# A change to a kernel

A Trainium2 kernel in raw Bass. Each change is traced through the code before it is run; then its result is given, and at the end why.

## The inputs

From the reference program:

~~~python
D_MODEL = 1024
BATCH = 1
SEQ = 256
DEPTH = 1
CTX_LEN = 256
GRID_W = 64
D_FOURIER = D_MODEL // 2
FOURIER_GROUPS = 4
FOURIER_GROUP_DIM = D_FOURIER // FOURIER_GROUPS
D_REC = D_MODEL - D_FOURIER
REC_HEADS = 4
REC_HEAD_DIM = D_REC // REC_HEADS
CHUNK = 64
SUB_CHUNK = 16
N_EXPERTS = 16
EC_CAPACITY_FACTOR = 2
D_EXPERT = 2816
NORM_EPS = 1e-6
D_IN = D_FOURIER + 5 * D_REC
N_ADA = 6
HEAD_DIM = 64
N_ATTN_HEADS = (D_MODEL // 2) // HEAD_DIM
ATTN_WIDTH = N_ATTN_HEADS * HEAD_DIM
MOBA_BLOCK = 256
MOBA_TOPK = 3
Q_CHUNK = 128
SGU_WIDTH = D_MODEL // 2
N_SGU_GROUPS = 8
SGU_GROUP_DIM = SGU_WIDTH // N_SGU_GROUPS
SGU_CHUNK = 128
D_FF = 4 * D_MODEL
N_MOD = 6
IN_WIDTH = 3 * ATTN_WIDTH + 2 * SGU_WIDTH + 2 * D_MODEL
EPS = 1e-6
_first_inputs = second_inputs
_narrow_inputs = second_inputs
DEPTH_3 = 2
N_ATT_HEADS = 8
ATT_WIDTH = N_ATT_HEADS * HEAD_DIM
N_CONV_GROUPS = 8
CONV_WIDTH = 512
MIX_WIDTH = ATT_WIDTH + CONV_WIDTH
IN_COLS = 4 * ATT_WIDTH + 4 * CONV_WIDTH
def setup_inputs(seed=0):
    out = dict(first_inputs(seed))
    for name, value in second_inputs(seed + 1).items():
        if name != "x":
            out[name + "_2"] = value
    for name, value in third_inputs(seed + 2).items():
        if name != "x":
            out[name + "_3"] = value
    return out
def setup_inputs(seed=0):
    import zlib
    import numpy as np
    out = dict(_drawn_inputs(seed))
    spreads = {}
    factors = {'ctx': 2.885,
     'c_ctx': 3.389,
     'g_mix': 4.074,
     'lb_logits': 3.625,
     'g_rec': 7.449,
     'g_ffn': 3.747,
     'b_ada_3': 8.0,
     'pre_norm_g_3': 7.95,
     'rel_bias_3': 8.0,
     'post_norm_g_3': 8.0}
    for name, (base, spread) in spreads.items():
        noise = np.random.default_rng([zlib.crc32(name.encode()), seed]).standard_normal(out[name].shape)
        drawn = base * np.exp(spread * noise) if base else spread * noise
        out[name] = jnp.asarray(drawn.astype(out[name].dtype))
    for name, factor in factors.items():
        out[name] = (out[name] * factor).astype(out[name].dtype)
    return out
~~~

## The kernel

This version passes the check below. Parts that the changes do not touch are left out, as marked.

~~~python
from contextlib import ExitStack
import numpy as np
import concourse.bass as bass
from concourse import mybir
F32 = mybir.dt.float32
F32R = mybir.dt.float32r
I32 = mybir.dt.int32
ALU = mybir.AluOpType
ACT = mybir.ActivationFunctionType
AX_X = mybir.AxisListType.X
P = 128
T = 256
NT = T // P
D = 1024
KD = D // P
EPS = 1e-6
HEADS = 4
EXPERTS = 16
SLOTS = 2 * T // EXPERTS
F_EXP = 2816
CG = 4
FJ = F_EXP // CG
FC = F_EXP // P
# ... lines 24 to 27 left out
WCOL = 384
UNIT = KD * WCOL
RING = 4
HI = 4
ADA_PASS = 3072
ADA_J = ADA_PASS // CG
EXP_UNITS = 24
LEVELS = 8
# ... lines 36 to 46 left out
CCOL = {}
_at = 0
for _n, _k in CONSTS:
    CCOL[_n] = (_at, _k)
    _at += _k
NCONST = _at
def constants():
    out = np.zeros((P, NCONST), np.float32)
    def put(name, a):
        at, k = CCOL[name]
        out[:, at:at + k] = np.asarray(a).reshape(P, k)
    i = np.arange(P)
    t = np.arange(T)
    put("ident", np.eye(P))
    put("ones", np.ones((P, P)))
    ang = 2 * np.pi * (np.outer(i, i) % P) / P
    put("dft_feat", np.concatenate([np.cos(ang), np.sin(ang)], 1))
# ... lines 64 to 67 left out
    put("causal", np.where(t[None, :] <= t[:, None], 0.0, NEG).reshape(NT, P, T).transpose(1, 0, 2))
    put("tri", (i[:, None] <= i[None, :]).astype(np.float32))
    put("slots", np.broadcast_to(np.arange(1, SLOTS + 1), (P, SLOTS)))
    lv = np.zeros((P, LEVELS, P))
    for n in range(LEVELS - 1):
# ... lines 73 to 75 left out
    lv[:, LEVELS - 1] = np.eye(P)
    put("levels", lv)
    off = np.arange(-(T - 1), T)
    n = np.abs(off)
    large = 8 + (np.log(np.maximum(n, 1).astype(np.float32) / np.float32(8)) / np.float32(np.log(128.0))
                 * np.float32(8)).astype(np.int32)
    bucket = np.where(off > 0, 16, 0) + np.where(n < 8, n, np.minimum(large, 15))
    count = sum(((n <= w // 2) & (n % d == 0)).astype(int) for w, d in ((128, 1), (512, 4), (2048, 16)))
    offsets = np.zeros((33, 512), np.float32)
# ... lines 85 to 96 stand in the diff
TAIL = 1
PAIRS = ATT // 2
IN3_ORDER = (0, 1, 2, 3, 4, 5, 6, 8, 9, 7, 10)
OUT3_ORDER = (0, 1, 2, 4, 5, 6, 7, 3)
UCOL = T + 2
class Plan:
    def __init__(self):
        self.n = 0
        self.ready = {}
        self.fill = [0] * SLOTS_ALL
        self.last = [None] * SLOTS_ALL
        self.before = {}
        self.where = {}
        self.used = {}
        self.counts = {"unit_used": 0, "ada_used": 0}
        self.turn = 0
# ... lines 113 to 115 left out
    def unit(self, dmas=1, by="unit_used", at=None):
        u = self.n
        self.n += 1
        if at is None:
            at = CYCLE[self.turn % RING]
            self.turn += 1
        self.where[u], self.before[u], self.last[at] = at, self.last[at], u
        self.fill[at] += 16 * dmas
        self.ready[u] = self.fill[at]
        self.counts[by] += 1
        self.used[u] = by, self.counts[by]
        return u
# ... lines 128 to 139 left out
    def dense(self, cols, kinds, turned=(), after=lambda i: None, flips=(), spare=(), order=None, pieces_of=None):
# ... lines 141 to 149 left out
        for n, k, inside in [pieces[i] for i in order or range(len(pieces))]:
# ... lines 151 to 166 left out
            if len(units) == 1:
                for it, bank in zip(items[1:], spare):
# ... lines 169 to 185 left out
def build(nc, inp, scratch, out):
    plan = Plan()
    ada = [[plan.unit() for _ in range(KD)]]
    ada.append([])
    def ada_after(i):
        if i < KD:
            ada[1].append(plan.unit())
# ... lines 193 to 203 stand in the diff
    for c0 in range(0, D, WCOL):
        w = min(WCOL, D - c0)
        u = plan.unit(2)
        ns = range(c0 // P, (c0 + w) // P)
        proj2.append(dict(u=u, c0=c0, w=w, items=[
            plan.block(u, n == ns[-1] and s == 1, n=n, col=n * P - c0, src=s) for s in (0, 1) for n in ns]))
    out2 = plan.dense(D, lambda n: ["merged"])
    ff1 = plan.dense(FF, lambda n: ["lat"], spare=(6, 7))
    ff2 = []
    for c0 in range(0, D, WCOL):
        w = min(WCOL, D - c0)
        us = []
        for _ in range(FF // D):
            us.append(plan.unit())
            if len(ada[5]) < KD:
                ada[5].append(plan.unit())
        ns = range(c0 // P, (c0 + w) // P)
        at = []
        for u in us:
            at.append([])
            for n in ns:
                if u == us[-1]:
                    it = plan.block(u, n == ns[-1], n=n, col=n * P - c0)
                    at[-1].append((it, plan.split(u, n * P - c0, w, it["done"])))
                else:
                    at[-1].append((None, plan.split(u, n * P - c0, w, plan.step(u, n == ns[-1]))))
        ff2.append(dict(us=us, c0=c0, w=w, at=at, items=[it for it, _ in at[-1]]))
    in3, out3 = [], []
    for _ in range(LAYERS3):
        in3.append(plan.dense(FF, lambda n: ["lat"], flips=[(FLIP_AT, "v")], spare=(6, 7), order=IN3_ORDER))
        out3.append(plan.dense(D, lambda n: ["cat"]))
    starts = {"in1": in1[0]["items"][0]["s"], "out1": out1[0]["items"][0]["s"], "in2": in2[0]["items"][0]["s"],
              "out2": out2[0]["items"][0]["s"], "ff1": ff1[0]["items"][0]["s"], "end": len(plan.splits)}
    ctx = ExitStack()
    with ctx:
        sems = {}
        def S(name):
            if name not in sems:
                sems[name] = ctx.enter_context(nc.semaphore(name))
            return sems[name]
        w_ready = [S(f"w_ready{i}") for i in range(SLOTS_ALL)]
        def sb(name, shape, dt=F32):
# ... lines 246 to 249 left out
        with nc.sbuf_tensor("w_hi_raw", [P, HI * KD * P], F32) as w_raw_t:
            w_raw = w_raw_t[:]
# ... lines 252 to 254 left out
        const = sb("const", [P, NCONST])
# ... lines 256 to 260 left out
        rs = sb("rs", [P, HEADS * T])
# ... lines 262 to 265 left out
        tail = sb("tail", [P, 776 + 1024])
# ... lines 267 to 276 left out
        u_lo = arena_parts("u_lo", 6 * 1024, KD * UCOL)
        arena = sb("arena", [P, 26 * 1024 + 64])
        ps = ctx.enter_context(nc.psum_tensor("ps", [P, 8, 512], F32))
        def ar(at, *shape):
            n = 1
            for s in shape:
                n *= s
            a = arena[:, at:at + n]
            if len(shape) == 2:
                a = a.rearrange("p (a b) -> p a b", a=shape[0])
            if len(shape) == 3:
                a = a.rearrange("p (a b c) -> p a b c", a=shape[0], b=shape[1])
            return a
        def C(name):
            at, k = CCOL[name]
            return const[:, at:at + k]
        ident, ones = C("ident"), C("ones")
        def V(name, n=0, k=1):
            return vec[:, VCOL[name] + n:VCOL[name] + n + k]
        K1 = 1024
        SQ = ar(0, KD, T)
# ... lines 298 to 305 left out
        U = ar(18 * K1, HEADS, T)
        Q = ar(19 * K1, HEADS, T)
        VT = ar(20 * K1, NT, 512)
        VC = ar(21 * K1, NT, 512)
        SG = ar(22 * K1, HEADS, T)
# ... lines 311 to 314 left out
        DFT = ar(2 * K1, NT, HEADS, T)
        QG = ar(0, 8, T)
        AT = ar(6 * K1, NT, HEADS, T)
        KT = ar(8 * K1, NT, 8, P)
        S0 = ar(14 * K1, 8, P)
        ROOTS = ar(0, NT * HEADS, P)
# ... lines 321 to 341 stand in the diff
        RELB = ar(22 * K1 + 512, ATT, P // ATT)
        OFFS = ar(25 * K1 + 512, 512)
# ... lines 344 to 350 stand in the diff
        UA = ar(9 * K1, 4, T)
        VS = ar(10 * K1, NT, 512)
        GA = ar(11 * K1, KD, T)
        GB = ar(13 * K1, KD, T)
# ... lines 355 to 383 left out
        R = rs[:, 0:UCOL]
        R_FIRST = rs[:, 512:512 + T]
        SUM2 = rs[:, 768:768 + T]
# ... lines 387 to 389 left out
        def slot(u, *shape, of=None):
            n = 1
            for s in shape:
                n *= s
            a = SLOT[plan.where[u]][:, 0:n] if of is None else of[:, plan.where[u], 0:n]
            if len(shape) == 2:
                return a.rearrange("p (a b) -> p a b", a=shape[0])
# ... lines 397 to 408 stand in the diff
            def load(u, dst, src):
                if plan.before[u] is not None:
                    name, n = plan.used[plan.before[u]]
                    sp.wait_ge(S(name), n)
                sp.dma_start(dst, src).then_inc(w_ready[plan.where[u]], 16)
            def load_ada(p, which=range(KD)):
                w, h = [(inp["w_ada"][0], 0), (inp["w_ada"][0], 1), (inp["w_ada_2"][0], 0),
                        (inp["w_ada_2"][0], 1), (inp["w_ada_3"][0], 0), (inp["w_ada_3"][1], 0)][p]
                for kc in which:
                    u = ada[p][kc]
                    load(u, slot(u, ADA_PASS), w[kc * P:(kc + 1) * P, h * ADA_PASS:(h + 1) * ADA_PASS])
# ... lines 420 to 424 left out
            sp.dma_start(X[:], inp["xT"]).then_inc(S("x_in"), 16)
            sp.dma_start(vec[:], inp["vec"]).then_inc(S("vec_in"), 16)
            sp.dma_start(const[:, 0:2 * P], inp["const"][:, 0:2 * P]).then_inc(S("small_in"), 16)
            sp.dma_start(CTX, inp["ctxT"]).then_inc(S("x_in"), 16)
            sp.dma_start(REL[0:33, :], inp["rel"]).then_inc(S("rel_in"), 16)
            sp.dma_start(OFFS[0:33, :], inp["offsets"]).then_inc(S("rel_in"), 16)
            load_ada(0)
            def after_in1(i):
                if i < KD:
                    load_ada(1, [i])
                if i == 2:
                    sp.dma_start(const[:, 2 * P:], inp["const"][:, 2 * P:]).then_inc(S("const_in"), 16)
                    sp.dma_start(WF, inp["w_fourier"][0].rearrange("g c d -> c g d")).then_inc(S("late_in"), 16)
                    sp.dma_start(WR[:], inp["w_router"][0].rearrange("(k p) e -> p k e", p=P)).then_inc(S("late_in"), 16)
            load_dense(in1, inp["w_in"][0], after_in1)
            for p in (2, 3):
                load_ada(p)
            load_dense(out1, inp["w_out"][0])
# ... lines 443 to 445 left out
            def load_expert(i):
                e, k = divmod(i, EXP_UNITS)
                if k < 16:
                    load(exp0 + i, slot(exp0 + i, F_EXP), (gate if k < 8 else up)[e, :, k % 8, :])
                else:
                    c0 = 3 * (k - 16)
                    c1 = min(c0 + 3, FC)
                    load(exp0 + i, slot(exp0 + i, (c1 - c0) * D), down[e, :, c0 * D:c1 * D])
# ... lines 454 to 471 stand in the diff
            sp.wait_ge(S(used_by[0]), used_by[1])
            view = inp["w_in_2"][0].rearrange("(k p) n -> p k n", p=P)
            for it in first["items"]:
                c = it["col"]
                sp.dma_start(slot(first["u"], KD, first["w"])[:, :, c:c + P],
                             view[:, :, first["c0"] + c:first["c0"] + c + P]).then_inc(S(plan.splits[it["s"]]["landed"]), 16)
# ... lines 478 to 486 left out
            v = inp["w_ff2_2"][0].rearrange("(b k p) n -> b p k n", b=FF // D, p=P)
            for i, g in enumerate(ff2):
                for b, u in enumerate(g["us"]):
                    load(u, slot(u, KD, g["w"]), v[b, :, :, g["c0"]:g["c0"] + g["w"]])
                    load_ada(5, range(KD)[4 * i + b:4 * i + b + 1])
# ... lines 492 to 494 left out
            for c in range(0, KD, 2):
                sp.wait_ge(S("x_final"), c + 2)
                sp.dma_start(out[:, c:c + 2, :], X[:, c:c + 2, :]).then_inc(S("stored"), 16)
            sp.wait_ge(S("stored"), 16 * KD // 2)
        @block.tensor
        def _(pe):
            def unit_ready(u):
                pe.wait_ge(w_ready[plan.where[u]], plan.ready[u])
            def count(ins, name):
                ins.then_inc(S(name), 1)
            def ada_unit(p, kc):
                u = ada[p][kc]
                unit_ready(u)
                if kc == 0 and p > 0:
                    pe.wait_ge(S("rows_out"), p)
                for i in range(2):
                    for j in range(CG):
                        at = ADA_J * j + ADA_J // 2 * i
                        m = pe.matmul(ps[32 * j:32 * j + 32, 6 + i, 0:ADA_J // 2], conds[:, kc, :],
                                      slot(u, ADA_PASS)[:, at:at + ADA_J // 2], start=(kc == 0),
                                      stop=(kc == KD - 1), skip_group_check=True)
                count(m, "unit_used")
            def turn(p):
                pe.wait_ge(S("rows_out"), p + 1)
                if p > 0:
                    pe.wait_ge(S("mod_ready"), p)
# ... lines 521 to 610 left out
            def raised_dense(units, two):
                def each(k, i):
# ... lines 613 to 640 left out
            pe.wait_ge(S("mod_ready"), 1)
# ... lines 642 to 649 left out
            def fill(k):
                for _ in range(k):
                    if todo:
                        p, kc = todo.pop(0)
# ... lines 654 to 684 left out
            for n in range(LEVELS):
                if n >= 1:
                    pe.wait_ge(S("qk_ready"), n)
                    pe.wait_ge(S("level_out"), n)
                base = 2 * ((n + 1) % 2)
                if n < LEVELS - 1:
                    mm = 1 << n
                    for t in range(NT):
                        for h in range(HEADS):
# ... lines 694 to 699 left out
                else:
                    for h in range(HEADS):
# ... lines 702 to 705 left out
                count(m, "level")
                if 2 <= n < 6:
# ... lines 708 to 711 left out
                    for g in range(4):
                        m = pe.transpose(ps[:, 5, P * g:P * g + P],
                                         KGC[:, 4 * (i % 2) + g, P * (i // 2):P * (i // 2) + P], ident)
                    count(m, "kt")
                if n >= 6:
# ... lines 717 to 724 left out
                    count(m, "s0")
                fill(2 if n < LEVELS - 1 else 0)
            pe.wait_ge(S("level_out"), LEVELS + 1)
            pe.wait_ge(S("s0_out"), 2)
            for h in range(HEADS):
                for t in range(NT):
# ... lines 731 to 750 stand in the diff
                for t in range(NT):
                    m = pe.matmul(ps[:, 4 + t, 0:16], H[:, k, P * t:P * t + P], WR[:, k, :],
                                  start=(k == 0), stop=(k == KD - 1))
            count(m, "logits")
            for t in range(NT):
                for k in range(KD):
                    m = pe.transpose(ps[:, 2 * t + k // 4, P * (k % 4):P * (k % 4) + P], H[:, k, P * t:P * t + P], ident)
            count(m, "h_turned")
            pe.wait_ge(S("aff"), 1)
# ... lines 760 to 766 stand in the diff
                m = pe.transpose(ps[:, 5, 16 * t:16 * t + 16], POS[0:16, P * t:P * t + P], ident[0:16, 0:16])
            count(m, "pos_turned")
            ada_unit(4, 6)
            pe.wait_ge(S("sel"), 1)
            pe.wait_ge(S("h_tok"), 4)
            for c in range(KD):
                for t in range(NT):
                    m = pe.matmul(ps[:, 3, SLOTS * c:SLOTS * c + SLOTS], HTOK[:, t, P * c:P * c + P], SEL[:, t, 0, :],
# ... lines 775 to 810 stand in the diff
                    s = plan.where[exp0 + k]
                    pe.wait_ge(w_ready[s], e * (16 * EXP_UNITS // SLOTS_ALL) + plan.ready[exp0 + k])
                    for i in range(2):
                        for j in range(CG):
                            at = FJ * j + FJ // 2 * i
                            m = pe.matmul(ps[32 * j:32 * j + 32, 2 * (k // 8) + i, 0:FJ // 2], XCUR[:, k % 8, :],
                                          SLOT[s][:, at:at + FJ // 2], start=(k % 8 == 0), stop=(k % 8 == 7),
                                          skip_group_check=True)
                    count(m, "unit_used")
                    each(k)
                pe.wait_ge(S("hid_t"), e + 1)
                pe.wait_ge(S("acc_done"), e + 1)
                for k in range(16, EXP_UNITS):
                    s = plan.where[exp0 + k]
                    pe.wait_ge(w_ready[s], e * (16 * EXP_UNITS // SLOTS_ALL) + plan.ready[exp0 + k])
                    c0 = 3 * (k - 16)
                    for c in range(c0, min(c0 + 3, FC)):
                        for j in range(CG):
                            at = D * (c - c0) + T * j
# ... lines 830 to 835 stand in the diff
                    for j in range(CG):
                        m = pe.matmul(ps[:, 4 + j, T * i:T * i + T], YE[32 * j:32 * j + 32, P * i:P * i + P],
                                      PGCUR[32 * j:32 * j + 32, :], start=True, stop=True)
# ... lines 839 to 846 stand in the diff
                for _ in range(QKV):
                    next(rest)
                def scores(c):
                    n = heads_done[0] + 2 * c
# ... lines 851 to 858 left out
                    count(m, "scores")
                def turn_probs(h):
# ... lines 861 to 864 left out
                    for kt in range(NT):
                        for t in range(NT):
                            m = pe.transpose(ps[:, 6, T * kt + P * t:T * kt + P * t + P],
                                             SC[:, n % 2, T * t + P * kt:T * t + P * kt + P], ident)
                    count(m, "pt")
                def values(c):
# ... lines 871 to 876 left out
                    for kt in range(NT):
                        for i in range(2):
                            m = pe.matmul(ps[64 * i:64 * i + 64, 7, 0:T], VA[:, kt, P * c + 64 * i:P * c + 64 * i + 64],
                                          PT[:, i, T * kt:T * kt + T], start=(kt == 0), stop=(kt == 1),
                                          skip_group_check=True)
                    count(m, "ao")
                def blocks(k):
                    for _ in range(k):
# ... lines 885 to 946 left out
        def _(act):
            made = {}
            def link(ins, name):
                made[name] = made.get(name, 0) + 1
                ins.then_inc(S(name), 1)
                act.wait_ge(S(name), made[name])
            def mark(ins, name):
                made[name] = made.get(name, 0) + 1
                ins.then_inc(S(name), 1)
# ... lines 956 to 962 left out
            def high_parts(end, group_end="end"):
                while split_next[0] < min(end, starts[group_end]):
# ... lines 965 to 968 left out
                    else:
                        act.wait_ge(w_ready[plan.where[c["u"]]], plan.ready[c["u"]])
                    if s >= HI:
                        act.wait_ge(S(plan.splits[s - HI]["done"][0]), plan.splits[s - HI]["done"][1])
# ... lines 973 to 985 left out
            def evacuate_scaled(it, dst, func=ACT.Identity, scale=1.0):
# ... lines 987 to 989 left out
                at = T if scale == 1.0 else T + 1
# ... lines 991 to 1042 left out
            def bias_row(h):
                r = P // ATT
                act.dma_start(scratch[h:h + 1, 0:P * 512].rearrange("a (r c j) -> (a r) c j", r=r, j=512)[:, :, 0:511],
                              BROW[r * h:r * h + r, 0:511].unsqueeze(1).broadcast_to([r, ATT, 511])).then_inc(S("bias_stored"), 16)
# ... lines 1047 to 1069 left out
            act.wait_ge(S("dft_feat"), 1)
            mark(act.activation(ar(2 * K1, 4, 512), ps[:, 0:4, :], ACT.Copy), "dft_out")
            act.wait_ge(S("dft_tok"), 1)
            mark(act.activation(Z, ps[:, 0:4, 0:T], ACT.Copy), "z_out")
            act.wait_ge(S("fourier"), 1)
            mark(act.activation(CAT[:, 0:HEADS, :], ps[:, 0:4, 0:T], ACT.Copy), "fourier_out")
            for i in range(4):
                act.wait_ge(S("kt"), i + 1)
                k = 4 * (i % 2)
                mark(act.activation(KT[:, i // 2, k:k + 4, :], ps[:, 5, :].rearrange("p (g d) -> p g d", g=4),
                                    ACT.Copy), "kt_out")
                if i == 0:
                    rows_out(2)
            for i in range(2):
                act.wait_ge(S("s0"), i + 1)
                mark(act.activation(S0[:, 4 * i:4 * i + 4, :], ps[:, 5, :].rearrange("p (g d) -> p g d", g=4),
                                    ACT.Copy), "s0_out")
# ... lines 1087 to 1089 left out
            high_parts(starts["out1"] + 3)
            act.preload_act_table(ACT.Sqrt)
            act.wait_ge(S("o_mean"), 1)
            mark(act.activation(rs[:, 0:NT * HEADS], rs[:, 0:NT * HEADS], ACT.Sqrt), "o_rooted")
            for g in out1:
                for it in g["items"]:
                    high_parts(it["s"] + HI, group[0])
                    act.wait_ge(S("evacuated"), it["b"] + 1)
                    mark(act.activation(SQ[:, it["n"], :], X[:, it["n"], :], ACT.Square), "x_squared")
# ... lines 1099 to 1101 left out
            for t in range(NT):
                mark(act.activation(AFF[:, t, :], AFF[:, t, :], ACT.Exp, bias=small[:, 40 + t:41 + t],
                                    accum_out=small[:, 42 + t:43 + t]), "aff_exp")
            act.wait_ge(S("h_turned"), 1)
            for t in range(NT):
                for i in range(2):
                    mark(act.activation(HTOK[:, t, 512 * i:512 * i + 512], ps[:, 2 * t + i, :], ACT.Copy), "h_tok")
# ... lines 1109 to 1132 stand in the diff
            result(EXPERTS - 1)
            high_parts(starts["in2"] + 3)
            for c in range(KD):
                raise_x(S_IN2, c, "x_new", c + 1)
            act.preload_act_table(ACT.Sqrt)
# ... lines 1138 to 1141 left out
            def flip_out(it):
                act.wait_ge(S(it["done"][0]), it["done"][1])
                mark(act.activation({"v": VA, "vs": VS}[it["flip"]][:, it["t"], :], ps[:, it["bank"], :], ACT.Copy),
# ... lines 1145 to 1175 left out
            def softmax_exp(rest, units, between=lambda h: None):
# ... lines 1177 to 1195 left out
                for c in range(PAIRS):
                    more = c + 1 < PAIRS
# ... lines 1198 to 1234 left out
            for t in range(NT):
                at = T - 1 - P * t
# ... lines 1237 to 1285 left out
        def _(dve):
            made = {}
            def link(ins, name="dve_step"):
                made[name] = made.get(name, 0) + 1
                ins.then_inc(S(name), 1)
                dve.wait_ge(S(name), made[name])
            def waits(name, n):
                dve.wait_ge(S(name), n)
# ... lines 1294 to 1297 left out
            def low_parts(end, group_end=None):
                while split_next[0] < min(end, starts[group_end or group[0]]):
                    s = split_next[0]
                    c = plan.splits[s]
                    at = slice(c["col"], c["col"] + P)
# ... lines 1303 to 1366 left out
            def mark(ins, name):
                made[name] = made.get(name, 0) + 1
                ins.then_inc(S(name), 1)
# ... lines 1370 to 1485 left out
            def level_out(n, level):
                waits("level", n + 1)
                base = 2 * (n % 2)
                if level < LEVELS:
                    mask = C("levels")[:, P * level:P * level + P].bitcast(I32)
                    for t in range(NT):
                        link(dve.copy_predicated(AT[:, t, :, P * t:P * t + P],
                                                 mask.unsqueeze(1).broadcast_to([P, HEADS, P]),
                                                 ps[:, base + t, :].rearrange("p (h x) -> p h x", h=HEADS)),
                             "dve_step" if t == 0 else "level_out")
                else:
                    for d in range(2):
                        link(dve.tensor_copy(AT[:, d, :, P * (1 - d):P * (1 - d) + P],
                                             ps[:, base + d, :].rearrange("p (h x) -> p h x", h=HEADS)),
# ... lines 1500 to 1502 left out
            for n in range(LEVELS):
                level_out(n, LEVELS - 1 if n == 0 else n - 1)
                waits("level", n + 2)
# ... lines 1506 to 1510 left out
                for a, side in ((KG, 0), (QG, 1)) if n < LEVELS - 1 else ((QG, 1),):
                    for d in range(2):
# ... lines 1513 to 1515 left out
                        link(tt(v, v, tot.unsqueeze(2).broadcast_to([P, 2 * nb, m]), ALU.mult),
                             "qk_ready" if a is QG and d == 1 else "dve_step")
                if n < LEVELS - 1:
# ... lines 1519 to 1521 left out
                if n in (5, 7):
                    mod_in(n // 2)
            level_out(LEVELS, LEVELS)
            waits("fourier_out", 1)
# ... lines 1526 to 1535 stand in the diff
            waits("o_rooted", 1)
            link(dve.reciprocal(root, root))
            full = [P, NT * HEADS, P]
            link(tt(ROOTS, ident.unsqueeze(1).broadcast_to(full), root.unsqueeze(2).broadcast_to(full), ALU.mult),
# ... lines 1540 to 1546 stand in the diff
            residual(out1, mod[:, 0, 16:24])
            rms(X, V("g_ffn", 0, 8), mod[:, 1, 8:16])
            waits("logits", 1)
            waits("modulated", 3 * KD)
            link(dve.tensor_copy(AFF, ps[:, 4:6, 0:16]), "logits_read")
            link(dve.tensor_reduce(small[:, 38:40], AFF, AX_X, ALU.max))
# ... lines 1553 to 1556 left out
            for t in range(NT):
                link(ts(AFF[:, t, :], AFF[:, t, :], small[:, 38 + t:39 + t], None, ALU.mult),
                     "dve_step" if t == 0 else "aff")
            waits("aff_turned", 1)
            work, mask, pos, one = WORK[0:16, :], MASK[0:16, :], POS[0:16, :], ONE[0:16, :]
            link(dve.tensor_copy(work, ps[0:16, 5, 0:T]))
            for _ in range(SLOTS // 8):
# ... lines 1564 to 1567 left out
            link(tt(pos, pos, mask, ALU.mult), "pos")
            waits("pos_turned", 1)
            link(dve.tensor_copy(POST, ps[:, 5, 0:32].rearrange("p (t e) -> p t e", t=NT)))
            for t in range(NT):
                link(tt(SEL[:, t, :, :], POST[:, t, :].unsqueeze(2).broadcast_to([P, EXPERTS, SLOTS]),
# ... lines 1573 to 1582 stand in the diff
                waits("unit_used", e * EXP_UNITS + (pe0 + 16))
                tt(HID.rearrange("p (i f) -> p i f", i=2), SIL, ps[:, 2:4, 0:FJ // 2], ALU.mult).then_inc(S("hid_done"), 1)
                waits("hid_done", e + 2)
                dve.transpose(HIDT, HID.rearrange("p (q c) -> p c q", c=FC)).then_inc(S("hid_t"), 1)
                waits("scattered", e + 2)
                tt(moe, moe, ps[:, 4:8, :], ALU.add).then_inc(S("acc_done"), 1)
                waits("acc_done", e + 2)
            group[0] = "out2"
            for c in range(KD):
                link(stt(X[:, c, :], MOE[:, c, :], mod[:, 1, 16 + c:17 + c], X[:, c, :], ALU.mult, ALU.add))
            link(dve.memset(rs[:, T:UCOL], 1.0))
# ... lines 1594 to 1597 left out
            waits("sil", EXPERTS)
            waits("unit_used", pe0 + EXPERTS * EXP_UNITS - EXP_UNITS + 16)
            link(tt(HID.rearrange("p (i f) -> p i f", i=2), SIL, ps[:, 2:4, 0:FJ // 2], ALU.mult), "hid_last")
            dve.transpose(HIDT, HID.rearrange("p (q c) -> p c q", c=FC)).then_inc(S("hid_t"), 1)
            waits("unit_used", pe0 + EXPERTS * EXP_UNITS - 5)
            raised_shift(mod[:, 2, 0:8])
            low_parts(starts["in2"] + 2)
            waits("scattered", EXPERTS + 1)
# ... lines 1606 to 1615 left out
            for c in range(1, KD):
                if c > 1:
                    waits("sum1", made["sum1"])
                mark(tt(SQ[:, 0, :], SQ[:, 0, :], SQ[:, c, :], ALU.add), "sum1")
# ... lines 1620 to 1634 left out
            def softmax(units, bias, ao_out, between=lambda h: None, gain=None):
# ... lines 1636 to 1672 left out
                for c in range(PAIRS):
                    more = c + 1 < PAIRS
# ... lines 1675 to 1750 left out
            for l in range(LAYERS3):
# ... lines 1752 to 1806 left out
                for i in range(KD + 3):
                    if i < KD:
                        mark(tt(MIX3[:, i, :], MIX3[:, i, :], rs[:, 0:T], ALU.mult), "mixed")
# ... lines 1810 to 1818 left out
        def _(pool):
            made = {}
            def link(ins, name="pool_step"):
                made[name] = made.get(name, 0) + 1
                ins.then_inc(S(name), 1)
                pool.wait_ge(S(name), made[name])
# ... lines 1825 to 1832 left out
            for n in range(LEVELS):
# ... lines 1834 to 1836 left out
                for d in range(2):
                    v = KGC[:, 4 * d:4 * d + 4, :].rearrange("p g (b two m) -> p (g b) two m", two=2, m=m)[:, :, d, :]
                    tot = pair[:, 2 * nb * d:2 * nb * d + 2 * nb, 1 - d]
                    link(pool.tensor_tensor(v, v, tot.unsqueeze(2).broadcast_to([P, 2 * nb, m]), ALU.mult),
                         "kgc_ready" if n == LEVELS - 1 and d == 1 else "pool_step")
                if n < LEVELS - 1:
                    o = nxt[n % 2][:, 0:4 * nb]
# ... lines 1844 to 1861 stand in the diff
    import concourse.bacc as _bacc
    from concourse.bass_utils import run_bass_kernel_spmd as _run
    a = {k: np.asarray(v) for k, v in inputs.items()}
    def feature_major(x):
        return np.ascontiguousarray(x.reshape(T, KD, P).transpose(2, 1, 0))
    names = {n: n for n, _ in VECTORS}
    vec = np.concatenate([a[n].reshape(-1, P).T for n in names], 1)
    const, offsets = constants()
    arrays = {
        "xT": feature_major(a["x"]), "ctxT": feature_major(a["ctx"]),
        "vec": np.ascontiguousarray(vec), "const": const, "offsets": offsets,
        "rel": np.concatenate([a["rel_bias_3"], np.ones((1, ATT), np.float32)], 0),
        "w_sgu": np.ascontiguousarray(a["w_sgu_2"][0].transpose(2, 0, 1)),
        "g_sgu": np.ascontiguousarray(np.broadcast_to(a["g_sgu_2"], (P, 512))),
# ... lines 1876 to 1883 left out
    inp = {n: nc.dram_tensor("in_" + n, v.shape, mybir.dt.from_np(v.dtype), kind="ExternalInput").ap()
# ... lines 1885 to 1889 left out
    return np.ascontiguousarray(r.results[0]["out_xT"].transpose(2, 1, 0).reshape(1, T, D))
~~~

## The check

Each version is built for the chip and then run in the instruction-level simulator with its race detector on. The run must end, and the outputs must be finite and agree with the reference within bounds. A version can fail by a data race, a semaphore race, a deadlock, NaN or inf, wrong values, a read of memory that it has not written, or a refusal by the build. The simulator fills memory that was never written with NaN and refuses most reads of bytes that still belong to an earlier tile.

## Change 1, to the kernel above

~~~diff
--- before.py
+++ after.py
@@ -85,12 +85,9 @@
     offsets[bucket, np.arange(off.size)] = 1.0
     offsets[32, :off.size] = np.where(count > 0, np.log(np.maximum(count, 1)), NEG)
     return out, offsets
-SLOTS_ALL = 8
+SLOTS_ALL = 12
 CYCLE = (2, 3, 1, 0)
-EXP_CYCLE = (6, 7, 4) + CYCLE + (5,)
 BROW_AT = 4
-GATHER_BANK = (5, 7)
-GATES_BANK = (6, 4)
 QKV = 10
 FLIP_AT = 13
 FIRST_HEAD = 6
@@ -193,11 +190,15 @@
     in1 = plan.dense(3072, lambda n: ["lat", "ctx"] if 8 <= n < 20 else ["lat"], [(8, 12)], ada_after)
     assert len(ada[1]) == KD
     ada += [[plan.unit() for _ in range(KD)] for _ in range(2)]
+    spare = CYCLE[(plan.turn + 3) % RING]
+    ada += [[plan.unit(at=spare)], []]
     out1 = plan.dense(D, lambda n: ["cat"])
-    ada += [[plan.unit() for _ in range(KD)], []]
+    o0, o1, o2 = [plan.where[g["u"]] for g in out1]
+    ada[4] += [plan.unit(at=s) for s in (spare, o0, o1, o2, spare, o0, o1)]
+    exp_cycle = (11, 7, 9, 8, 10, 6, 4, o2, spare, o0, o1, 5)
     exp0, pe0 = plan.n, plan.counts["unit_used"]
     for i in range(EXPERTS * EXP_UNITS):
-        plan.unit(at=EXP_CYCLE[i % SLOTS_ALL])
+        plan.unit(at=exp_cycle[i % SLOTS_ALL])
     assert EXP_UNITS % SLOTS_ALL == 0
     in2 = plan.dense(4608, lambda n: ["lat"], flips=[(FLIP_AT, "v"), (21, "vs")], spare=(6, 7), pieces_of="in2_first")
     proj2 = []
@@ -321,21 +322,25 @@
         CAT = ar(4 * K1, KD, T)
         Z = ar(18 * K1, HEADS, T)
         WF = ar(24 * K1 + 512, HEADS, P)
-        HTOK = ar(2 * K1, NT, D)
-        XS = ar(8 * K1, KD, EXPERTS * SLOTS)
-        PG = ar(16 * K1, NT, EXPERTS, CG * SLOTS)
-        SEL = ar(1 * K1, NT, EXPERTS, SLOTS)
-        PGT = ar(12 * K1, EXPERTS, T)
-        SIL = ar(16 * K1, 2, FJ // 2)
-        HID = ar(17 * K1, FJ)
-        HIDT = ar(18 * K1, FC, SLOTS)
-        YE = ar(19 * K1, 256)
-        XCUR = ar(0, KD, SLOTS)
-        PGCUR = ar(19 * K1 + 512, T)
+        def over(name, at, *shape):
+            n = shape[0] if len(shape) == 1 else shape[0] * shape[1]
+            a = const[:, CCOL[name][0] + at:CCOL[name][0] + at + n]
+            return a if len(shape) == 1 else a.rearrange("p (a b) -> p a b", a=shape[0])
+        HTOK = ar(0, NT, D)
         MOE = ar(2 * K1, KD, T)
-        WORK = ar(256, T)
-        MASK = ar(512, T)
-        POS = ar(768, T)
+        SEL = ar(7 * K1, NT, EXPERTS, SLOTS)
+        XCUR = over("dft_feat", 0, KD, SLOTS)
+        PGCUR = over("dft_feat", 256, T)
+        HIDT = over("dft_feat", 512, FC, SLOTS)
+        WORK = over("levels", 0, T)
+        MASK = over("levels", 256, T)
+        POS = over("levels", 512, T)
+        PGRAW = over("levels", 768, NT, CG * SLOTS)
+        SIL = tail[:, 0:FJ].rearrange("p (a b) -> p a b", a=2)
+        HID = tail[:, FJ:2 * FJ]
+        YE = tail[:, 2 * FJ:2 * FJ + 256]
+        SELCUR = rs[:, 832:832 + NT * SLOTS].rearrange("p (t s) -> p t s", t=NT)
+        AFFCUR = rs[:, 896:896 + NT]
         AFF = rs[:, 512:544].rearrange("p (t e) -> p t e", t=NT)
         POST = rs[:, 544:576].rearrange("p (t e) -> p t e", t=NT)
         ONE = rs[:, 576:832]
@@ -344,7 +349,7 @@
         REL = ar(22 * K1, ATT)
         BROW = ar(25 * K1, 512)
         SLOT = [ring[:, i, :] for i in range(RING)] + \
-            [w_raw[:, 0:UNIT], ar(4 * K1, UNIT), ar(20 * K1, UNIT), ar(23 * K1, UNIT)]
+            [w_raw[:, 0:UNIT]] + [ar(i * K1, UNIT) for i in (4, 20, 23, 8, 11, 14, 17)]
         QA2 = ar(2 * K1, 4, T)
         KA2 = ar(3 * K1, 4, T)
         VA = ar(23 * K1 + 8, NT, 512)
@@ -397,12 +402,6 @@
             if len(shape) == 3:
                 return a.rearrange("p (a b c) -> p a b c", a=shape[0], b=shape[1])
             return a
-        def gate_selection(eng, t):
-            full = [P, EXPERTS, CG, SLOTS]
-            eng.tensor_tensor(PG[:, t, :, :].rearrange("p e (j s) -> p e j s", j=CG),
-                              SEL[:, t, :, :].unsqueeze(2).broadcast_to(full),
-                              AFF[:, t, :].unsqueeze(2).unsqueeze(3).broadcast_to(full),
-                              ALU.mult).then_inc(S(f"gated{t}"), 1)
         block = ctx.enter_context(nc.Block())
         @block.sync
         def _(sp):
@@ -454,18 +453,28 @@
             def used(u):
                 name, n = plan.used[u]
                 sp.wait_ge(S(name), n)
+            sp.wait_ge(S("kt"), 4)
+            load_expert(0)
             load_ada(4, range(1))
+            sp.wait_ge(S("level"), LEVELS + 1)
+            load_expert(2)
+            sp.wait_ge(S("qk_ready"), LEVELS)
             sp.wait_ge(S("bias_stored"), 16 * ATT)
+            load_expert(1)
+            sp.wait_ge(S("s0"), 2)
+            load_expert(3)
+            sp.wait_ge(S("o_done"), HEADS)
+            load_expert(4)
+            load_ada(4, range(1, 2))
             sp.wait_ge(S("x_split"), 3 * KD)
-            load_expert(0)
-            load_expert(1)
-            load_ada(4, range(1, 3))
+            load_expert(5)
+            load_ada(4, range(2, 4))
             used(out1[-1]["u"])
-            load_expert(2)
-            load_ada(4, range(3, KD))
+            load_expert(6)
+            load_ada(4, range(4, KD))
             sp.wait_ge(S("h_turned"), 1)
-            load_expert(7)
-            for i in [3, 4, 5, 6] + list(range(8, EXPERTS * EXP_UNITS)):
+            load_expert(11)
+            for i in list(range(7, 11)) + list(range(12, EXPERTS * EXP_UNITS)):
                 load_expert(i)
             first = in2[0]
             used_by = plan.used[plan.before[first["u"]]]
@@ -731,20 +740,21 @@
                     pe.matmul(ps[:, h, 0:T], VT[:, t, P * h:P * h + P], AT[:, t, h, :], start=(t == 0), stop=False)
                 for d in range(2):
                     m = pe.matmul(ps[:, h, 0:T], S0[:, 4 * d + h, :], QG[:, 4 * d + h, :], start=False, stop=(d == 1))
-            count(m, "o_done")
-            pe.wait_ge(S("o_squared"), 1)
-            for t in range(NT):
-                for h in range(HEADS):
+                count(m, "o_done")
+            for h in range(HEADS):
+                pe.wait_ge(S("o_squared"), h + 1)
+                for t in range(NT):
                     m = pe.matmul(ps[:, 5, HEADS * t + h:HEADS * t + h + 1], SQ[:, h, P * t:P * t + P], ones[:, 0:1],
                                   start=True, stop=True)
             count(m, "o_summed")
+            ada_unit(4, 0)
             pe.wait_ge(S("o_diagonal"), 1)
             for t in range(NT):
-                m = pe.matmul(ps[:, 6 + t, :], ones, ROOTS[:, HEADS * t:HEADS * t + HEADS, :], start=True, stop=True)
+                m = pe.matmul(ps[:, 4 + t, :], ones, ROOTS[:, HEADS * t:HEADS * t + HEADS, :], start=True, stop=True)
             count(m, "o_spread")
             dense(out1)
             column_sums(False)
-            for kc in range(3):
+            for kc in range(1, 4):
                 ada_unit(4, kc)
             for k in range(KD):
                 pe.wait_ge(S("modulated"), 2 * KD + k + 1)
@@ -760,7 +770,7 @@
             for t in range(NT):
                 m = pe.transpose(ps[0:16, 5, P * t:P * t + P], AFF[:, t, :], ident)
             count(m, "aff_turned")
-            for kc in range(3, 6):
+            for kc in range(4, 6):
                 ada_unit(4, kc)
             pe.wait_ge(S("pos"), 1)
             for t in range(NT):
@@ -775,36 +785,26 @@
                                   start=(t == 0), stop=(t == NT - 1))
             count(m, "x_first")
             ada_unit(4, 7)
-            def gather(c):
-                if c >= 2:
-                    pe.wait_ge(S("xs_out"), c - 1)
+            def turn_gates(e):
+                pe.wait_ge(S("pg_raw"), e + 1)
                 for t in range(NT):
-                    m = pe.matmul(ps[:, GATHER_BANK[c % 2], :], HTOK[:, t, P * c:P * c + P], SEL[:, t, :, :],
-                                  start=(t == 0), stop=(t == NT - 1))
-                count(m, "xs")
-            def turn_gates(g):
-                if g == 0:
+                    m = pe.transpose(ps[:, 6, P * t:P * t + P], PGRAW[:, t, :], ident)
+                count(m, "gates")
+            def gather(e, c):
+                if c == 0:
+                    pe.wait_ge(S("sel_cur"), e + 1)
+                for i in (c, c + 1):
                     for t in range(NT):
-                        pe.wait_ge(S(f"gated{t}"), 1)
-                if g == 1:
-                    pe.wait_ge(S("mod_ready"), 5)
-                if g >= 2:
-                    pe.wait_ge(S("pgt_out"), g - 1)
-                for i in range(2):
-                    for t in range(NT):
-                        m = pe.transpose(ps[:, GATES_BANK[g % 2], T * i + P * t:T * i + P * t + P],
-                                         PG[:, t, 2 * g + i, :], ident)
-                count(m, "pgt")
+                        m = pe.matmul(ps[:, 5, SLOTS * i:SLOTS * i + SLOTS], HTOK[:, t, P * i:P * i + P], SELCUR[:, t, :],
+                                      start=(t == 0), stop=(t == NT - 1))
+                if c == KD - 2:
+                    count(m, "gathered")
             def beside_first(k):
-                if k < 16 and k % 2 == 0:
-                    gather(k // 2)
                 if k == 0:
                     turn(4)
-                if k in (1, 3, 5, 7, 9, 11, 13):
-                    turn_gates(k // 2)
-                if k == 14:
-                    turn_gates(7)
-            def expert(e, each=lambda k: None):
+                if k == 8:
+                    pe.wait_ge(S("mod_ready"), 5)
+            def expert(e, each=lambda k: None, more=True):
                 pe.wait_ge(S("xcur"), e + 1)
                 pe.wait_ge(S("hid_done"), e + 1)
                 for k in range(16):
@@ -830,6 +830,12 @@
                             m = pe.matmul(ps[32 * j:32 * j + 32, 4, 0:T], HIDT[:, c, :], SLOT[s][:, at:at + T],
                                           start=(c == 0), stop=(c == FC - 1), skip_group_check=True)
                     count(m, "unit_used")
+                    if k == 16:
+                        turn_gates(e)
+                    if more and 17 <= k < 17 + KD // 2:
+                        gather(e, 2 * (k - 17))
+                if more:
+                    pe.wait_ge(S("xcur"), e + 2)
                 pe.wait_ge(S("ye"), e + 1)
                 pe.wait_ge(S("pgcur"), e + 1)
                 for i in range(2):
@@ -839,8 +845,9 @@
                 count(m, "scattered")
             pe.sem_inc(S("scattered"), 1)
             expert(0, beside_first)
-            with pe.Fori(1, EXPERTS) as e:
+            with pe.Fori(1, EXPERTS - 1) as e:
                 expert(e)
+            expert(EXPERTS - 1, more=False)
             rest = raised_dense(in2, True)
             heads_done = [0]
             def attention(rest, units, QA, KA):
@@ -1109,24 +1116,29 @@
             act.wait_ge(S("x_first"), 1)
             mark(act.activation(XCUR, ps[:, 3, 0:KD * SLOTS].rearrange("p (k s) -> p k s", k=KD), ACT.Copy), "xcur")
             rows_out(4)
-            for i in range(KD):
-                act.wait_ge(S("xs"), i + 1)
-                mark(act.activation(XS[:, i, :], ps[:, GATHER_BANK[i % 2], :], ACT.Copy), "xs_out")
-                act.wait_ge(S("pgt"), i + 1)
-                mark(act.activation(PGT[:, 2 * i:2 * i + 2, :],
-                                    ps[:, GATES_BANK[i % 2], :].rearrange("p (e t) -> p e t", e=2), ACT.Copy), "pgt_out")
             def gate(e):
                 act.wait_ge(S("unit_used"), e * EXP_UNITS + (pe0 + 8))
                 act.wait_ge(S("hid_done"), e + 1)
                 act.activation(SIL, ps[:, 0:2, 0:FJ // 2], ACT.Silu).then_inc(S("sil"), 1)
+            def gates_out(e):
+                act.wait_ge(S("gates"), e + 1)
+                act.wait_ge(S("scattered"), e + 1)
+                act.activation(PGCUR, ps[:, 6, 0:T], ACT.Copy).then_inc(S("pgcur"), 1)
+            def gathered_out(e):
+                act.wait_ge(S("gathered"), e + 1)
+                act.activation(XCUR, ps[:, 5, 0:KD * SLOTS].rearrange("p (k s) -> p k s", k=KD),
+                               ACT.Copy).then_inc(S("xcur"), 1)
             def result(e):
                 act.wait_ge(S("unit_used"), e * EXP_UNITS + (pe0 + EXP_UNITS))
                 act.wait_ge(S("scattered"), e + 1)
                 act.activation(YE, ps[:, 4, 0:T], ACT.Copy).then_inc(S("ye"), 1)
             with act.Fori(0, EXPERTS - 1) as e:
                 gate(e)
+                gates_out(e)
+                gathered_out(e)
                 result(e)
             gate(EXPERTS - 1)
+            gates_out(EXPERTS - 1)
             group[0] = "out2"
             act.wait_ge(S("unit_used"), pe0 + EXPERTS * EXP_UNITS - 5)
             high_parts(starts["in2"] + 1)
@@ -1526,10 +1538,11 @@
             split(CAT, 0, HEADS)
             group[0] = "in2"
             low_parts(starts["out1"] + 3)
-            waits("o_done", 1)
             O = ar(K1, HEADS, T)
-            link(dve.tensor_copy(O, ps[:, 0:4, 0:T]))
-            link(tt(SQ[:, 0:4, :], O, O, ALU.mult), "o_squared")
+            for h in range(HEADS):
+                waits("o_done", h + 1)
+                link(dve.tensor_copy(O[:, h, :], ps[:, h, 0:T]))
+                link(tt(SQ[:, h, :], O[:, h, :], O[:, h, :], ALU.mult), "o_squared")
             waits("o_summed", 1)
             root = rs[:, 0:NT * HEADS]
             link(ts(root, ps[:, 5, 0:NT * HEADS], 1.0 / P, EPS, ALU.mult, ALU.add), "o_mean")
@@ -1540,7 +1553,7 @@
                  "o_diagonal")
             waits("o_spread", 1)
             o = O.rearrange("p h (t x) -> p t h x", t=NT)
-            link(tt(o, o, ps[:, 6:8, :].rearrange("p t (h x) -> p t h x", h=HEADS), ALU.mult))
+            link(tt(o, o, ps[:, 4:6, :].rearrange("p t (h x) -> p t h x", h=HEADS), ALU.mult))
             for h in range(HEADS):
                 link(stt(CAT[:, HEADS + h, :], O[:, h, :], V("g_rec", h), SG[:, h, :], ALU.mult, ALU.mult))
                 split(CAT, HEADS + h)
@@ -1573,10 +1586,8 @@
                         C("slots").unsqueeze(1).broadcast_to([P, EXPERTS, SLOTS]), ALU.is_equal),
                      "dve_step" if t == 0 else "sel")
             dve.sem_inc(S("hid_done"), 1)
-            gate_selection(dve, 0)
+            link(dve.memset(MOE, 0.0), "acc_done")
             mod_in(4)
-            waits("xs", KD)
-            link(dve.memset(MOE, 0.0), "acc_done")
             moe = MOE.rearrange("p (j i) t -> p j (i t)", j=CG)
             with dve.Fori(0, EXPERTS - 1) as e:
                 waits("sil", e + 1)
@@ -1844,18 +1855,27 @@
                     link(pool.tensor_tensor(o, pair[:, :, 0], pair[:, :, 1], ALU.mult))
                     cur = o
             pool.wait_ge(S("sel"), 1)
-            gate_selection(pool, 1)
-            pool.wait_ge(S("xs_out"), KD)
-            xs = XS.rearrange("p k (e s) -> p k e s", e=EXPERTS)
-            pool.wait_ge(S("pgt_out"), EXPERTS // 2)
-            xs = xs[:, :, 1:, :]
-            with pool.Fori(0, EXPERTS - 1) as e:
-                pool.wait_ge(S("scattered"), e + 1)
-                pool.tensor_copy(PGCUR, PGT[:, e, :]).then_inc(S("pgcur"), 1)
-                pool.wait_ge(S("unit_used"), e * EXP_UNITS + (pe0 + 16))
-                pool.tensor_copy(XCUR, xs[:, :, e, :]).then_inc(S("xcur"), 1)
-            pool.wait_ge(S("scattered"), EXPERTS)
-            pool.tensor_copy(PGCUR, PGT[:, EXPERTS - 1, :]).then_inc(S("pgcur"), 1)
+            later = SEL[:, :, 1:, :]
+            full = [P, NT, CG, SLOTS]
+            def gates_of(e):
+                pool.tensor_copy(AFFCUR, AFF[:, :, e]).then_inc(S("aff_cur"), 1)
+                pool.wait_ge(S("aff_cur"), e + 1)
+                pool.tensor_tensor(PGRAW.rearrange("p t (j s) -> p t j s", j=CG),
+                                   SELCUR.unsqueeze(2).broadcast_to(full),
+                                   AFFCUR.unsqueeze(2).unsqueeze(3).broadcast_to(full),
+                                   ALU.mult).then_inc(S("pg_raw"), 1)
+                pool.wait_ge(S("pg_raw"), e + 1)
+            link(pool.tensor_copy(SELCUR, SEL[:, :, 0, :]))
+            gates_of(0)
+            pool.tensor_copy(SELCUR, later[:, :, 0, :]).then_inc(S("sel_cur"), 1)
+            with pool.Fori(1, EXPERTS - 1) as e:
+                pool.wait_ge(S("gates"), e)
+                pool.wait_ge(S("gathered"), e)
+                gates_of(e)
+                pool.tensor_copy(SELCUR, later[:, :, e, :]).then_inc(S("sel_cur"), 1)
+            pool.wait_ge(S("gates"), EXPERTS - 1)
+            pool.wait_ge(S("sel_cur"), EXPERTS - 1)
+            gates_of(EXPERTS - 1)
             pool.wait_ge(S("evacuated"), out_by(in3[0], 0))
             link(pool.memset(ZP, 0.0), "zp_zero")
 def kernel(**inputs):
~~~

### Trace

1. Hunks in order.
   - Plan: `SLOTS_ALL` 8 to 12. `ada[4][0]` is planned before `out1`, the other seven after it on `spare, o0, o1, o2`. New `exp_cycle`.
   - Arena: HTOK 0, MOE 2K, SEL 7K. XCUR, PGCUR and HIDT go over `dft_feat` and what follows it. WORK, MASK, POS and PGRAW go over `levels`. SIL, HID and YE go in `tail`, SELCUR and AFFCUR in `rs`. Slots 8 to 11 are at 8K, 11K, 14K, 17K.
   - `gate_selection` is removed.
   - sync: earlier expert loads with new waits.
   - PE: `o_done` and `o_squared` per head, `o_spread` in banks 4,5, `ada_unit(4, 0)` earlier, `gather` and `turn_gates` inside each expert, last expert peeled.
   - ACT: `gates_out`, `gathered_out`. DVE: per-head O, MOE memset without the `xs` wait. Pool: `gates_of` chain.

2. Slot arithmetic. UNIT = 8*384 = 3072. Slot 5 is 4K-7K, 8 is 8-11K, 9 is 11-14K, 10 is 14-17K, 11 is 17-20K, 6 is 20-23K, 7 is 23-26K. HTOK is 2*1024 (0-2K), MOE 2-4K, SEL 2*16*32 = 1024 (7-8K). They are disjoint. `w_raw` has 4096 columns, so slot 4 fits.

3. Do the overlays fit? XCUR is 256, PGCUR 256, HIDT 22*32 = 704, total 1216 columns from `dft_feat`. `dft_feat` is 256 wide, so 960 columns lie over later constants. Their order and widths are left out. A token DFT table of two 256x256 matrices would be 1024 wide. `causal`, `tri` and `slots` cannot be placed from the print. `levels` is 8*128 = 1024; WORK, MASK and POS take 768 and PGRAW 2*128 = 256, an exact fit. `tail` is 1800 wide; SIL 704 + HID 704 + YE 256 = 1664. Its other users are left out.

4. Are overlay readers finished? DVE passes `fourier_out` before HIDT, ACT passes `fourier` before XCUR. The masks in `levels` are read by DVE's own `level_out`, each linked, before WORK. PGRAW is written after `sel`. Ordered.

5. Ada slot order. PE runs kc 0, out1, kc 1 to 3, 4, 5, 6, 7, the plan order, so `unit_used` totals match. `spare` carries kc 0, 1, 5; o0 carries 2, 6; o1 carries 3, 7; o2 carries 4. The load of kc 1 waits for kc 0, used after `o_summed`. kc 2 and 3 wait for out1 units. kc 5 waits for kc 1, which PE runs after out1. No wait asks for an expert unit. Units 7 to 10 then wait for kc 4, 5, 6, 7, all ahead of expert 0 on PE. Unit 12 waits for unit 0. No cycle. Dropping eight turns leaves `turn % 4` unchanged.

6. Ready counts: 24/12 = 2 fills per slot per expert, 16*24/12 = 32 per `e`. Correct for e = 0, 1, 15.

7. First arena loads.
   - Unit 0 to slot 11 after `kt` 4: Z (18K) was read for `fourier`, which ACT passed before `kt_out`, and Z overwrote U. Q at 19K: its last reader is left out.
   - Unit 2 to 11-14K after `level` 9, the last level matmuls.
   - Unit 1 to 23-26K after `qk_ready` 8 and `bias_stored`, so BROW and OFFS are finished.
   - Unit 3 to 8-11K after `s0` 2, so KT is read.
   - Unit 4 to 14-17K after `o_done` 4, so S0 is read.
   - Unit 5 to 20-23K after `x_split` 24, so VT and SG are read.
   - Unit 6 to w_raw after out1's last unit. Unit 11 to 4-7K after `h_turned`.
   KG, KGC and the scan scratch have unseen addresses.

8. Per-head O. QG is 0-2K; head h reads QG[h] and QG[4+h]. DVE then writes O[h] at 1K+256h, which is QG[4+h], and SQ[h], which is QG[h]. Both belong only to the finished head. For h = 0 PE is on bank 1 while DVE reads bank 0. ROOTS over SQ waits for `o_summed`. Closed by `waits("o_done", h + 1)`.

9. `o_spread` in banks 4,5: bank 5's sums are read into `root` before `o_diagonal`, which PE awaits. Could dense(out1) write bank 4 or 5 while DVE still multiplies O? Its first chunks may use the Fourier half of CAT before the split of head 0. The bank assignment is left out; a race follows only if one of its first items is in bank 4 or 5. Open.

10. Do banks 6,7 hold kc 0 across out1 and column_sums? The old code issued `ada_unit(4, 0)` straight after `column_sums(False)` with no wait on its result, and wrote 6 and 7; sums there would have been overwritten before their reader. So the sums are elsewhere. `ada_after` interleaves ada with in1, and only later groups name `spare=(6, 7)`, which points to dense staying out of them. `rows_out` 4 must precede kc 0: `mod_in(3)` runs at n = 7 on DVE, so rows 3 were copied.

11. Expert 0. `xcur` 1 comes from `x_first`. At k = 0 `turn(4)` waits for `rows_out` 5, issued after that xcur. At k = 8 PE waits for `mod_ready` 5; DVE reaches `mod_in(4)` after one memset. MOE's memset is over 2-4K, where HTOK no longer lies. At k = 16 PE has `hid_t` 1 and `acc_done` 1, then `turn_gates(0)` waits for `pg_raw` 1, then gathers at k = 17, 18, 19, 20 (c = 0, 2, 4, 6), `gathered` 1 at c = 6. ACT copies PGCUR, then XCUR (xcur 2), then YE. PE awaits xcur 2, ye 1, pgcur 1, then scatters over banks 4 to 7. Banks 4, 5 and 6 are all read by then.

12. Middle trip e = 7. Banks 4 to 6 are reused only after `acc_done` 8, DVE's read of expert 6. PGCUR waits for `scattered` 8; XCUR is rewritten after `gathered` 8, behind the k < 16 matmuls, which complete in order on TensorE (the Trainium skill, PSUM). Each gather column pair starts and stops before the next start, so cleared bits of bank 5 lose nothing.

13. Pool. SELCUR = SEL[0], linked. `gates_of(0)`: `aff_cur` 1, `pg_raw` 1, both awaited. SELCUR = later[0] = SEL[1], `sel_cur` 1. Trip 1 waits for `gates` 1 (PGRAW free) and `gathered` 1, which PE reached only after `sel_cur` 1, so the re-read is ordered. Trip 14: later[14] = SEL[15], `sel_cur` 15. Then `gates` 15 and `sel_cur` 15 precede `gates_of(15)`. Operands are SBUF with three free dims, legal for GpSimd.

14. Last expert. `more=False` omits gather and the xcur wait; `xcur` 16 came from `gathered_out(14)`. `gates_out(15)` is issued. ACT then waits for pe0+384-5, unit 18 used; slot 4 holds positions 6 and 18, so w_raw is free. in2's first slot is `spare`, last used by unit 20, which needs nothing more from ACT. Slots 6 to 11 end by unit 17, so `raised_shift` after the same count meets only slot 5's unit 23, which the old cycle also placed there. `u_lo` (2064 columns from 6K) crosses SEL; Pool's last SEL read precedes `sel_cur` 15, hence gather(14) and that count.

15. SELCUR and AFFCUR (832-898) lie past ONE's 832, inside SUM2. AFF lies in R_FIRST. Printed writes of new sums follow `scattered` 17, which depends on `pg_raw` 16. Lines 1594 to 1597 are left out.

16. Weighing: every printed handshake counts correctly and no cycle appears. What stays open is unseen: constant widths, `tail`, early arena tenants, the out1 bank order. The riskiest new access is XCUR's copy out of bank 5 ahead of the scatter, closed by `pe.wait_ge(S("xcur"), e + 2)`. The forecast is a pass; the next likeliest outcome is a race.

Verdict before the run: it passes the check (chance of passing: 77 in 100).

### Result

The version passed the check. It also gave the right result on a Trainium2 chip.

## Why change 1 passed

A near version failed with a data race:

~~~text
RaceCondition: Single-core race (core 0)
WRITE(u_lo) without proper synchronization with prior op WRITE(arena) that updates w_ready5 to 512, but this WRITE only waited on w_ready5 >= 496. The prior op is SDMA packets on HWDGE queue of SP (qSPDynamicHW) engines 0,1,2,3,4,5,6,7,8,9,10,11,12,13,14,15 (#440 on engine 0).
Prior Instruction I-921 :  SP DMACopy wait:S[unit_used]>=420 out=[dt.float32@arena_set+4096:[[26688, 128], [1, 3072]]] in=[dt.float32@in_w_exp_down_set+43262976:[[22528, 128], [1, 3072]]] queue=qSPDynamicHW mode=Copy oob_is_err=True cce_op=AluOpType.bypass single_packet=False ant_dge_precooked=True  update:S[w_ready5]+=16
[cut]
~~~

From that version to this one:

~~~diff
--- before.py
+++ after.py
@@ -196,5 +196,5 @@
     o0, o1, o2 = [plan.where[g["u"]] for g in out1]
     ada[4] += [plan.unit(at=s) for s in (spare, o0, o1, o2, spare, o0, o1)]
-    exp_cycle = (11, 7, 9, 8, 10, 6, 4, 5, o2, spare, o0, o1)
+    exp_cycle = (11, 7, 9, 8, 10, 6, 4, o2, spare, o0, o1, 5)
     exp0, pe0 = plan.n, plan.counts["unit_used"]
     for i in range(EXPERTS * EXP_UNITS):
@@ -474,6 +474,6 @@
             load_ada(4, range(4, KD))
             sp.wait_ge(S("h_turned"), 1)
-            load_expert(7)
-            for i in range(8, EXPERTS * EXP_UNITS):
+            load_expert(11)
+            for i in list(range(7, 11)) + list(range(12, EXPERTS * EXP_UNITS)):
                 load_expert(i)
             first = in2[0]
~~~

The easiest place to break is slot 5, `ar(4 * K1, UNIT)`, arena columns 4096 to 7168, beside `u_lo`, which starts at 6144. DVE starts `raised_shift(mod[:, 2, 0:8])` after `waits("unit_used", pe0 + EXPERTS * EXP_UNITS - 5)`, which covers the last expert's units only up to 18.

The near cycle had slot 5 at position 7, so its last load was unit 19. The message's source offset, 43262976 = 15·128·22528 + 9·1024, is expert 15 with `c0` 9, which is unit 19. It writes 3072 columns from 4096 and so reaches `u_lo`. The wait implied only `w_ready5` 496, not 512.

Here `exp_cycle` ends in 5, so slot 5's last load is unit 23. That is also outside the wait, but `c1 = min(c0 + 3, FC)` gives 22 − 21 = 1 block, 1024 columns, 4096 to 5120, below `u_lo`. Its previous load, unit 11 (4096 to 6912), does overlap, and the wait covers it. Slot 8, which `u_lo` also enters (8192 to 8208), last holds unit 15, likewise covered.

The rule, from the message: a write needs a wait that covers an earlier SP DMA write to the same bytes.

The trace in hindsight. The forecast was right. Step 14 decided it only in part. It found that the DVE count leaves slot 5's unit 23 open, but closed that with "which the old cycle also placed there". The old cycle does place units 7, 15 and 23 there. What protects both versions is that unit 23 is one 1024-column block ending at 5120, which the trace never computed. Step 16 ranked the XCUR copy as riskiest instead. Steps 3, 7, 9, 10 and 15 rested on left-out lines: constant widths, early arena tenants, the banks of out1 and of the column sums, and lines 1594 to 1597. The pass shows that the checker found no fault in them, and the stated chip result was right too.

To carry over. When a ring's slot order changes and a later buffer overlaps one slot, find which unit is loaded there last, how many columns that unit writes, and whether the later writer's count covers it.
